# A change to a kernel

A Trainium2 kernel in Tile for eight cores. Each change is traced through the code before it is run; then its result is given, and at the end why.

## The inputs

From the reference program:

~~~python
D_MODEL = 2048
BATCH = 1
SEQ = 256
DEPTH = 1
MIX_W = D_MODEL // 2
DIFF_HEADS = 8
DIFF_HEAD_DIM = MIX_W // DIFF_HEADS // 2
DIFF_V_DIM = 2 * DIFF_HEAD_DIM
CONV_CH = MIX_W
CONV_WIDTH = 31
RET_HEADS = 8
RET_HEAD_DIM = MIX_W // RET_HEADS
N_BRANCH = 3
XATTN_HEADS = 4
XATTN_HEAD_DIM = D_MODEL // XATTN_HEADS
MEM_TOKENS = 256
FFN_HIDDEN = -(-8 * D_MODEL // (3 * 256)) * 256
ROPE_THETA = 10000.0
Q_BLOCK = 128
RET_CHUNK = 128
EPS = 1e-6
NEG_INF = -1e30
IN_SPLITS = [MIX_W, MIX_W, MIX_W,
             2 * CONV_CH,
             MIX_W, MIX_W, MIX_W, MIX_W,
             N_BRANCH * D_MODEL]
IN_COLS = sum(IN_SPLITS)
kernel_name = "hybrid_diffattn_conformer_retention_block"
_drawn_inputs = setup_float32
def setup_float32(seed: int = 0) -> dict:
    key = jax.random.key(0)
    ks = jax.random.split(key, 24)
    f32 = jnp.float32
    def nrm(k, shape, fan_in):
        return jax.random.normal(k, shape, f32) * fan_in ** -0.5
    def gain(k, shape):
        return 1.0 + 0.02 * jax.random.normal(k, shape, f32)
    return {
        "x": jax.random.normal(ks[0], (BATCH, SEQ, D_MODEL), f32),
        "mem": jax.random.normal(ks[1], (BATCH, MEM_TOKENS, D_MODEL), f32),
        "norm_mix": gain(ks[2], (DEPTH, D_MODEL)),
        "w_in": nrm(ks[3], (DEPTH, D_MODEL, IN_COLS), D_MODEL),
        "diff_lambda": 0.1 * jax.random.normal(ks[4], (DEPTH, 4, DIFF_HEAD_DIM), f32),
        "diff_subln": gain(ks[5], (DEPTH, DIFF_V_DIM)),
        "conv_w": nrm(ks[6], (DEPTH, CONV_WIDTH, CONV_CH), CONV_WIDTH),
        "conv_b": 0.02 * jax.random.normal(ks[7], (DEPTH, CONV_CH), f32),
        "conv_ln_g": gain(ks[8], (DEPTH, CONV_CH)),
        "conv_ln_b": 0.02 * jax.random.normal(ks[9], (DEPTH, CONV_CH), f32),
        "ret_gn_g": gain(ks[10], (DEPTH, MIX_W)),
        "w_branch": nrm(ks[11], (DEPTH, N_BRANCH, MIX_W, D_MODEL), MIX_W),
        "w_out": nrm(ks[12], (DEPTH, D_MODEL, D_MODEL), D_MODEL),
        "norm_xattn": gain(ks[13], (DEPTH, D_MODEL)),
        "norm_mem": gain(ks[14], (DEPTH, D_MODEL)),
        "xattn_wq": nrm(ks[15], (DEPTH, D_MODEL, D_MODEL), D_MODEL),
        "xattn_wkv": nrm(ks[16], (DEPTH, D_MODEL, 2 * D_MODEL), D_MODEL),
        "xattn_wo": nrm(ks[17], (DEPTH, D_MODEL, D_MODEL), D_MODEL),
        "norm_ffn": gain(ks[18], (DEPTH, D_MODEL)),
        "ffn_w13": nrm(ks[19], (DEPTH, D_MODEL, 2 * FFN_HIDDEN), D_MODEL),
        "ffn_w2": nrm(ks[20], (DEPTH, FFN_HIDDEN, D_MODEL), FFN_HIDDEN),
        "norm_final": gain(ks[21], (D_MODEL,)),
    }
def setup_float32(seed=0):
    import zlib
    import numpy as np
    out = dict(_drawn_inputs(seed))
    spreads = {}
    factors = {'norm_mix': 2.689,
     'diff_lambda': 8.0,
     'diff_subln': 5.912,
     'conv_b': 4.267,
     'conv_ln_g': 8.0,
     'conv_ln_b': 8.0,
     'ret_gn_g': 8.0,
     'norm_xattn': 8.0,
     'norm_mem': 8.0,
     'norm_ffn': 12.021,
     'norm_final': 7.615}
    for name, (base, spread) in spreads.items():
        noise = np.random.default_rng([zlib.crc32(name.encode()), seed]).standard_normal(out[name].shape)
        drawn = base * np.exp(spread * noise) if base else spread * noise
        out[name] = __import__('jax').numpy.asarray(drawn.astype(out[name].dtype))
    for name, factor in factors.items():
        out[name] = (out[name] * factor).astype(out[name].dtype)
    return out
def setup_inputs():
    return {k: jnp.asarray(v).astype(jnp.bfloat16) for k, v in setup_float32(0).items()}
~~~

## The kernel

This version passes the check below. Parts that the changes do not touch are left out, as marked.

~~~python
import math
import numpy as np
import ml_dtypes
import concourse.bass as bass
import concourse.tile as tile
from concourse import mybir
from concourse.replica_groups import get_cc_xor_peer_info
BF = mybir.dt.bfloat16
HF = mybir.dt.float16
F32 = mybir.dt.float32
ALU = mybir.AluOpType
ACTF = mybir.ActivationFunctionType
AX = mybir.AxisListType
GROUPS = [list(range(8))]
CORES = ("core_a", "core_b", "hbm")
EPS = 1e-6
HID = 704
def input_shard_spec():
    return {
        "conv_w": (None, None, CORES),
        "conv_b": (None, CORES),
        "conv_ln_g": (None, CORES),
# ... lines 23 to 32 left out
def _tables():
    def bf(a):
        return np.asarray(a, np.float32).astype(ml_dtypes.bfloat16)
    ident = np.eye(128, dtype=np.float32)
    def rot(half, blocks):
        p = np.zeros((128, 128), np.float32)
        size = 2 * half
        for b in range(blocks):
            for i in range(half):
                p[b * size + i + half, b * size + i] = -1.0
                p[b * size + i, b * size + i + half] = 1.0
        return p
    mask = np.where(np.arange(128)[None, :] <= np.arange(128)[:, None], 0.0, -1e30)
    t = np.arange(256, dtype=np.float32)
# ... lines 47 to 63 left out
    dec *= 128 ** -0.5
    return bf(ident), packed, trig, dec.reshape(1024, 256).astype(np.float16)
def kernel(tc, ins, outs):
    nc = tc.nc
# ... lines 68 to 79 left out
    OFF = {'wca': 0, 'wcb': 4096, 'wrq': 8192, 'wrk': 12288, 'wtk': 16384, 'wdq': 28672, 'wdk': 32768, 'wg0': 36864, 'wg1': 45056, 'wg2': 53248, 'w13': 0, 'aa0': 45056, 'wkv': 61440, 'wo': 61440, 'gfin': 69632, 'aT0': 73728, 'aT1': 75264, 'wb': 77824, 'aa1': 77824, 'xt': 90112, 'memt': 90112, 'x1a0': 90112, 'x1a1': 94336, 'diag': 98560, 'mT': 98560, 'oa0': 98560, 'oa1': 102656, 'xT': 106752, 'o0': 106752, 'o1': 110848, 'wq': 114944, 'wout': 131328, 'w2': 114944, 'x_junk': 139520, 'm_junk': 151808, 'yall': 139520, 'x2a0': 139520, 'x2a1': 143744, 'mga0': 151808, 'mga1': 156032, 'cst': 151808, 'csta': 153856, 'fa0': 151808, 'fa1': 156032, 'tabs': 77824, 'packed': 164352, 'x10': 164352, 'x11': 165376, 'mgd0': 166400, 'rgs': 167168, 'yc': 168192, 'u': 169216, 'rq_o': 169792, 'rk_o': 170304, 'dq_o': 170816, 'dk_o': 171328, 'x20': 167168, 'x21': 168192, 'x2h0': 169216, 'x2h1': 169728, 'x2l0': 170240, 'x2l1': 170752, 'oT0': 171264, 'x1p0': 57344, 'x1p1': 57888, 'x2p0': 58432, 'x2p1': 58976, 'fp0': 59520, 'fp1': 60064, 'fact0': 90112, 'fth00': 98560, 'fth01': 99968, 'fact1': 94336, 'fth10': 101376, 'fth11': 102784, 'cmu': 155904, 'xn': 114944, 'mn': 0, 'kh': 160256, 'vh': 162304, 'wsrc': 151808}
    from contextlib import ExitStack
    with ExitStack() as st:
        P_ = st.enter_context(tc.tile_pool(name="main", bufs=1))
        BIG = st.enter_context(tc.tile_pool(name="big", bufs=1))
        class P:
            @staticmethod
            def tile(shape, dtype, name):
                if name in OFF:
                    return BIG.tile(shape, dtype, name=name, offset=OFF[name])
                return P_.tile(shape, dtype, name=name)
        st.enter_context(tc.manual_schedule(engines={mybir.EngineType.PE, mybir.EngineType.Pool}))
        WK = st.enter_context(tc.tile_pool(name="wk", bufs=2))
        nhalf = P.tile([128, 4], F32, name="nhalf")
        nc.gpsimd.memset(nhalf[:], -0.5)
        def rsq(dst, src):
            nc.gpsimd.tensor_tensor(dst, src, nhalf[0:src.shape[0], 0:src.shape[1]], op=ALU.pow)
        PS = st.enter_context(tc.tile_pool(name="ps", bufs=1, space=bass.MemoryType.PSUM))
        def psA(shape, name, dtype=F32):
            return PS.tile(shape, dtype, name=name, tag="A", bufs=4)
        def psB(shape, name, dtype=F32):
            return PS.tile(shape, dtype, name=name, tag="B", bufs=2)
        def psC(shape, name, dtype=F32):
            return PS.tile(shape, dtype, name=name, tag="C", bufs=2)
        loads = []
        depth = [3]
        def load(dst, src):
            d = nc.sync.dma_start(out=dst, in_=src)
            if len(loads) >= depth[0]:
                tc.add_manual_dep(
                    d.ins, loads[-depth[0]].ins.name,
                    mybir.DependencyInfo(mybir.DependencyClass.Sync, mybir.DependencyReason.DATA),
                    reason="pace",
                )
            loads.append(d)
            return d
        xt = P.tile([128, 2, 2048], BF, name="xt")
        for t in range(2):
            load(xt[:, t, :], x[0, t * 128:(t + 1) * 128, :])
        ident = P.tile([128, 128], BF, name="ident")
        nc.scalar.dma_start(out=ident[:], in_=ident_d[:, :])
        gv = P.tile([32, 128], BF, name="gv")
        nc.scalar.dma_start(out=gv[0:16, :], in_=ins["norm_mix"][0, :].rearrange("(k p) -> k p", p=128))
        nc.scalar.dma_start(out=gv[16:32, :], in_=ins["norm_mem"][0, :].rearrange("(k p) -> k p", p=128))
        def colload(dst, col0, width, halves=2):
            ks = 16 // halves
            for hh in range(halves):
                load(
                    dst[:, hh * ks:(hh + 1) * ks, :],
                    w_in[0, hh * ks * 128:(hh + 1) * ks * 128, bass.ds(pid * width + col0, width)]
                    .rearrange("(k p) c -> p k c", p=128),
                )
        wca = P.tile([128, 16, 128], BF, name="wca"); colload(wca[:], 3072, 128)
        wcb = P.tile([128, 16, 128], BF, name="wcb"); colload(wcb[:], 4096, 128)
        wg = []
        def gload(b):
            w_ = P.tile([128, 16, 256], BF, name=f"wg{b}")
            colload(w_[:], 9216 + b * 2048, 256)
            wg.append(w_)
        gload(0)
        sv = P.tile([40, 128], BF, name="sv")
# ... lines 141 to 148 left out
        packed = P.tile([128, 384], BF, name="packed")
        nc.sync.dma_start(out=packed[:], in_=packed_d[:, :])
        rotd, rotr, mask = packed[:, 0:128], packed[:, 128:256], packed[:, 256:384]
        wrq = P.tile([128, 16, 128], BF, name="wrq"); colload(wrq[:], 5120, 128)
        tabs = P.tile([128, 4, 256], HF, name="tabs")
        nc.sync.dma_start(out=tabs[:].rearrange("p a b -> p (a b)"), in_=trig_d[:, :])
        wrk = P.tile([128, 16, 128], BF, name="wrk"); colload(wrk[:], 6144, 128)
        dec = P.tile([128, 256], HF, name="dec")
        nc.sync.dma_start(out=dec[:], in_=dec_d[bass.ds(pid * 128, 128), :])
        dl = P.tile([128, 4, 64], BF, name="dl")
# ... lines 159 to 163 left out
        wtk = P.tile([128, 16, 384], BF, name="wtk")
        colload(wtk[:, :, 0:128], 7168, 128)
        colload(wtk[:, :, 128:256], 8192, 128)
        colload(wtk[:, :, 256:384], 2048, 128)
        wdq = P.tile([128, 16, 128], BF, name="wdq"); colload(wdq[:], 0, 128)
        wdk = P.tile([128, 16, 128], BF, name="wdk"); colload(wdk[:], 1024, 128)
        def rms_norm(src, name, dve_tiles=0):
            ss = P.tile([128, 2], F32, name=f"{name}_ss")
            rc = P.tile([128, 2], F32, name=f"{name}_rc")
            s2 = P.tile([128, 2], F32, name=f"{name}_s2")
            junk = P.tile([128, 2048], BF, name=f"{name}_junk")
            sn = P.tile([128, 2, 2048], HF, name=f"{name}n")
            for t in range(2):
                if t < dve_tiles:
                    nc.scalar.activation(junk[:, 0:1024], src[:, t, 0:1024], ACTF.Square, scale=2048 ** -0.5, accum_out=ss[:, t:t + 1])
                    nc.vector.scalar_tensor_tensor(junk[:, 1024:2048], in0=src[:, t, 1024:2048], scalar=1.0 / 2048, in1=src[:, t, 1024:2048],
                                                   op0=ALU.mult, op1=ALU.mult, accum_out=s2[:, t:t + 1])
                    nc.vector.tensor_scalar(rc[:, t:t + 1], ss[:, t:t + 1], s2[:, t:t + 1], EPS, op0=ALU.add, op1=ALU.add)
                else:
                    nc.scalar.activation(junk[:], src[:, t, :], ACTF.Square, scale=2048 ** -0.5, accum_out=ss[:, t:t + 1])
                    nc.vector.tensor_scalar(rc[:, t:t + 1], ss[:, t:t + 1], EPS, None, op0=ALU.add)
                rsq(rc[:, t:t + 1], rc[:, t:t + 1])
                nc.vector.tensor_scalar(sn[:, t, :], src[:, t, :], rc[:, t:t + 1], None, op0=ALU.mult)
            return sn, rc
        def rms_T(sn, gsl, name):
            sT = P.tile([128, 16, 256], HF, name=f"{name}T")
            for g4 in range(4):
                p = psA([128, 4, 256], f"{name}_tp{g4}", HF)
                for t in range(2):
                    for kk in range(4):
                        k = g4 * 4 + kk
                        nc.tensor.transpose(p[:, kk, t * 128:(t + 1) * 128], sn[:, t, k * 128:(k + 1) * 128], ident16[:])
                if g4 % 2 == 0:
                    nc.vector.tensor_tensor(
                        sT[:, g4 * 4:g4 * 4 + 4, :], p[:],
                        gcol[:, gsl + g4 * 4:gsl + g4 * 4 + 4].unsqueeze(2).broadcast_to([128, 4, 256]), op=ALU.mult)
                else:
                    for kk in range(4):
                        k = g4 * 4 + kk
                        nc.scalar.activation(sT[:, k, :], p[:, kk, :], ACTF.Copy, scale=gcol[:, gsl + k:gsl + k + 1])
            return sT
        ident16 = P.tile([128, 128], HF, name="ident16")
        nc.gpsimd.tensor_copy(ident16[:], ident[:])
        wsrc = P.tile([128, 256], HF, name="wsrc")
        nc.vector.memset(wsrc[:], 0.0)
        def warm(n, name):
            p = psC([128, 256], name)
            for i in range(n):
                nc.tensor.matmul(p[:], lhsT=wsrc[:, 0:128], rhs=wsrc[:], start=True, stop=True)
        warm(40, "warm0")
        xn, rx = rms_norm(xt, "x", 1)
        gcol = P.tile([128, 32], F32, name="gcol")
        pt = psC([128, 32], "pt_g", BF)
        nc.tensor.transpose(pt[:], gv[:], ident[0:32, 0:32])
        nc.vector.tensor_copy(gcol[:], pt[:])
        xT = rms_T(xn, 0, "x")
        gload(2)
        memt = P.tile([128, 2, 2048], BF, name="memt")
        for t in range(2):
            load(memt[:, t, :], mem[0, t * 128:(t + 1) * 128, :])
        xs = P.tile([128, 2, 256], BF, name="xs")
        load(xs[:], x[0, :, bass.ds(pid * 256, 256)].rearrange("(t p) c -> p t c", p=128))
        wkv = P.tile([128, 16, 512], BF, name="wkv")
# ... lines 227 to 229 left out
        wb = P.tile([128, 3, 8, 256], BF, name="wb")
        for b in range(3):
            load(wb[:, b], ins["w_branch"][0, b, :, :].rearrange("(k p) c -> p k c", p=128))
        def kload(dst, src, pieces=2):
            ks = 16 // pieces
            for hh in range(pieces):
                load(dst[:, hh * ks:(hh + 1) * ks, :],
                     src[hh * ks * 128:(hh + 1) * ks * 128, :].rearrange("(k p) c -> p k c", p=128))
        wout = P.tile([128, 16, 256], BF, name="wout"); kload(wout[:], ins["w_out"][0, :, :])
        wq = P.tile([128, 16, 512], BF, name="wq"); kload(wq[:], ins["xattn_wq"][0, :, :], 4)
        class Exchange:
            def __init__(self, outs, stream):
                self.ctx = tc.collective(replica_groups=GROUPS, shared_outs=outs, sems=len(outs), stream=stream)
                self.cc = self.ctx.__enter__()
            def gather(self, i, dst, src):
                inc = self.cc.remote_dma_broadcast_einops(dst, src, remote_sem=self.cc.sems[i], repeat="R p f -> S p R f")
                self.cc.wait_inc(self.cc.sems[i], inc, acquire=[dst])
            def swap(self, i, dst, mine):
                for arm in tc.SwitchCoreId([mybir.EngineType.Pool], n=128):
                    par = arm.logical % 2
                    peer = get_cc_xor_peer_info(arm.logical, 1)
                    self.cc.remote_dma(dst[:, par], mine, remote_sem=self.cc.sems[i], pid=peer.peer_pid,
                                       routing_id=peer.peer_routing_id, dma_engine_mask=peer.peer_dma_mask)
                    self.cc.wait_inc(self.cc.sems[i], bin(peer.peer_dma_mask).count("1"), acquire=[dst[:, 1 - par]])
            def close(self):
                self.ctx.__exit__(None, None, None)
        def projT(w_, c0, name):
            p = psA([128, 256], name)
            for k in range(16):
                nc.tensor.matmul(p[:], lhsT=w_[:, k, c0:c0 + 128], rhs=xT[:, k, :], start=k == 0, stop=k == 15)
            return p
        def rope_raw(p, name):
            raw = WK.tile([128, 256], HF, name=f"{name}_raw", tag="b", bufs=5)
            nc.scalar.copy(raw[:], p[:])
            return raw
        def rope_fin(p, raw, rotm, ti, name):
            pr_ = psB([128, 256], f"{name}_rot")
            nc.tensor.matmul(pr_[:], lhsT=rotm, rhs=raw[:], start=True, stop=True)
            t1 = WK.tile([128, 256], F32, name=f"{name}_t1", tag="f", bufs=10)
            nc.vector.tensor_tensor(t1[:], p[:], tabs[:, ti, :], op=ALU.mult)
            t2 = WK.tile([128, 256], F32, name=f"{name}_t2", tag="f", bufs=10)
            nc.vector.tensor_tensor(t2[:], pr_[:], tabs[:, ti + 1, :], op=ALU.mult)
            o = P.tile([128, 256], HF, name=f"{name}_o")
            nc.vector.tensor_tensor(o[:], t1[:], t2[:], op=ALU.add)
            return o
        pca = projT(wca, 0, "pca")
        can = WK.tile([128, 256], F32, name="can", tag="f", bufs=10)
        nc.scalar.activation(can[:], pca[:], ACTF.Copy, scale=0.5)
        pcb = projT(wcb, 0, "pcb")
        cth = WK.tile([128, 256], F32, name="cth", tag="f", bufs=10)
        nc.scalar.activation(cth[:], pcb[:], ACTF.Tanh, scale=0.5)
        u = P.tile([128, 286], HF, name="u")
        nc.vector.memset(u[:, 0:30], 0.0)
        nc.vector.scalar_tensor_tensor(u[:, 30:286], in0=cth[:], scalar=1.0, in1=can[:], op0=ALU.add, op1=ALU.mult)
        gth = P.tile([128, 3, 2, 256], HF, name="gth")
        def gate(b, c):
            p = projT(wg[b], c * 128, f"pg{b}{c}")
            nc.scalar.activation(gth[:, b, c, :], p[:], ACTF.Tanh, scale=0.5)
        gate(0, 0)
        scol = P.tile([128, 40], F32, name="scol")
# ... lines 290 to 292 left out
        lnh = P.tile([128, 2], F32, name="lnh")
        nc.vector.tensor_scalar_mul(lnh[:], scol[:, 32:34], 0.5)
        sub8 = P.tile([128, 1], F32, name="sub8")
        nc.vector.tensor_scalar_mul(sub8[:], scol[:, 35:36], 0.8)
        identf = P.tile([128, 128], F32, name="identf")
        nc.gpsimd.tensor_copy(identf[:], ident[:])
        ones = P.tile([128, 128], BF, name="ones")
        nc.gpsimd.memset(ones[:], 1.0)
        onesf = P.tile([128, 128], F32, name="onesf")
        nc.gpsimd.memset(onesf[:], 1.0)
        lp = P.tile([128, 2, 64], F32, name="lp")
        nc.vector.tensor_tensor(lp[:], dl[:, 0::2, :], dl[:, 1::2, :], op=ALU.mult)
        ls = P.tile([128, 2], F32, name="ls")
        nc.vector.tensor_reduce(ls[:], lp[:], axis=AX.X, op=ALU.add)
        le = P.tile([128, 2], F32, name="le")
        nc.scalar.activation(le[:], ls[:], ACTF.Exp)
        nlam = P.tile([128, 1], F32, name="nlam")
        nc.vector.scalar_tensor_tensor(nlam[:], in0=le[:, 1:2], scalar=-0.2, in1=le[:, 0:1], op0=ALU.add, op1=ALU.subtract)
        diag = P.tile([128, 31, 128], BF, name="diag")
# ... lines 312 to 314 left out
        gate(0, 1)
        prq = projT(wrq, 0, "prq")
        rqraw = rope_raw(prq, "rq")
        pconv = psB([128, 256], "pconv")
        for k in range(31):
            nc.tensor.matmul(pconv[:], lhsT=diag[:, k, :], rhs=u[:, k:k + 256], start=k == 0, stop=k == 30)
        yc = P.tile([128, 256], F32, name="yc")
        nc.vector.tensor_scalar(yc[:], pconv[:], scol[:, 31:32], None, op0=ALU.add)
        ycb = WK.tile([128, 2, 256], HF, name="ycb", bufs=1)
        nc.scalar.activation(ycb[:, 0, :], pconv[:], ACTF.Identity, bias=scol[:, 31:32])
        nc.scalar.activation(ycb[:, 1, :], pconv[:], ACTF.Square, bias=scol[:, 31:32])
        rqT = rope_fin(prq, rqraw, rotr, 2, "rq")
        prk = projT(wrk, 0, "prk")
        rkraw = rope_raw(prk, "rk")
        pst = psB([128, 4], "pst")
        for i in range(4):
            nc.tensor.matmul(pst[:, i:i + 1], lhsT=ycb[:, i // 2, (i % 2) * 128:(i % 2 + 1) * 128], rhs=ones[:, 0:1], start=True, stop=True)
        cst = P.tile([128, 4], F32, name="cst")
        nc.vector.tensor_copy(cst[:], pst[:])
        csta = P.tile([128, 8, 4], F32, name="csta")
# ... lines 335 to 337 left out
        rv = P.tile([128, 2, 128], HF, name="rv")
        dv = P.tile([128, 2, 128], HF, name="dv")
        rgs = P.tile([128, 2, 128], F32, name="rgs")
        def tk(t):
            p = psA([128, 384], f"ptk{t}")
            for k in range(16):
                nc.tensor.matmul(p[:], lhsT=xT[:, k, t * 128:(t + 1) * 128], rhs=wtk[:, k, :], start=k == 0, stop=k == 15)
            nc.vector.tensor_copy(rv[:, t, :], p[:, 0:128])
            nc.scalar.copy(dv[:, t, :], p[:, 256:384])
            th = WK.tile([128, 128], F32, name=f"rgth{t}", tag="rgth")
            nc.scalar.activation(th[:], p[:, 128:256], ACTF.Tanh, scale=0.5)
            nc.vector.scalar_tensor_tensor(rgs[:, t, :], in0=th[:], scalar=1.0, in1=p[:, 128:256], op0=ALU.add, op1=ALU.mult)
        yrT = P.tile([128, 256], HF, name="yrT")
        def ret_scores(t):
            sc = []
            for kb in range(t + 1):
                p = psB([128, 128], f"prs{t}{kb}")
                nc.tensor.matmul(p[:], lhsT=rkT[:, kb * 128:(kb + 1) * 128], rhs=rqT[:, t * 128:(t + 1) * 128], start=True, stop=True)
                s_ = WK.tile([128, 128], HF, name=f"rsc{t}{kb}", tag=f"rsc{kb}")
                d0 = 0 if kb == t else 128
                nc.vector.tensor_tensor(s_[:], p[:], dec[:, d0:d0 + 128], op=ALU.mult)
                sc.append(s_)
            return sc
        def ret_out(t, sc):
            py = psB([128, 128], f"pry{t}")
            for kb in range(t + 1):
                nc.tensor.matmul(py[:], lhsT=sc[kb][:], rhs=rv[:, kb, :], start=kb == 0, stop=kb == t)
            bs = WK.tile([128, 6], F32, name=f"rbs{t}", tag="rbs")
            nc.vector.bn_stats(bs[:], py[:])
            ba = WK.tile([128, 2], F32, name=f"rba{t}", tag="rba")
            nc.vector.bn_aggr(ba[:], bs[:])
            rs = WK.tile([128, 1], F32, name=f"rrs{t}", tag="rrs")
            nc.vector.tensor_scalar(rs[:], ba[:, 1:2], EPS, None, op0=ALU.add)
            rsq(rs[:], rs[:])
            yn = WK.tile([128, 128], F32, name=f"ryn{t}", tag="ryn")
            nc.vector.tensor_scalar(yn[:], py[:], ba[:, 0:1], rs[:], op0=ALU.subtract, op1=ALU.mult)
            yb_ = WK.tile([128, 128], HF, name=f"ryb{t}", tag="ryb")
            nc.vector.scalar_tensor_tensor(yb_[:], in0=yn[:], scalar=0.5, in1=rgs[:, t, :], op0=ALU.mult, op1=ALU.mult)
            return yb_
        def ret_T(t, yb_):
            pT = psC([128, 128], f"pryT{t}", HF)
            nc.tensor.transpose(pT[:], yb_[:], ident16[:])
            nc.scalar.activation(yrT[:, t * 128:(t + 1) * 128], pT[:], ACTF.Copy, scale=scol[:, 34:35])
        gate(1, 0)
        rkT = rope_fin(prk, rkraw, rotr, 2, "rk")
        gate(1, 1)
        tk(0)
        tk(1)
        yall = P.tile([128, 3, 8, 256], HF, name="yall")
        PAIR = [P.tile([128, 2, 2, 256], HF, name=n) for n in ("kh", "vh")]
        kvs = P.tile([128, 4, 256], HF, name="kvs")
        xy = Exchange([yall[:, 0], yall[:, 1], yall[:, 2], PAIR[0][:], PAIR[1][:]], "y")
        rsc0 = ret_scores(0)
        mn, rm = rms_norm(memt, "m")
        pdq = projT(wdq, 0, "pdq")
        dqraw = rope_raw(pdq, "dq")
        rsc1 = ret_scores(1)
        csm = WK.tile([128, 4], F32, name="csm")
        nc.vector.tensor_reduce(csm[:], csta[:].rearrange("p r f -> p f r"), axis=AX.X, op=ALU.add)
        nc.vector.tensor_scalar(csm[:], csm[:], 1.0 / 1024, None, op0=ALU.mult)
        cm2 = WK.tile([128, 2], F32, name="cm2")
        nc.vector.tensor_tensor(cm2[:], csm[:, 0:2], csm[:, 0:2], op=ALU.mult)
        nc.vector.tensor_tensor(csm[:, 2:4], csm[:, 2:4], cm2[:], op=ALU.subtract)
        nc.vector.tensor_scalar(csm[:, 2:4], csm[:, 2:4], 0.0, EPS, op0=ALU.max, op1=ALU.add)
        rsq(csm[:, 2:4], csm[:, 2:4])
        ryb0 = ret_out(0, rsc0)
        pdk = projT(wdk, 0, "pdk")
        dkraw = rope_raw(pdk, "dk")
        ryb1 = ret_out(1, rsc1)
        dqT = rope_fin(pdq, dqraw, rotd, 0, "dq")
        gate(2, 0)
        dkT = rope_fin(pdk, dkraw, rotd, 0, "dk")
        ret_T(0, ryb0)
        gate(2, 1)
        ret_T(1, ryb1)
        xy.gather(2, yall[:, 2], yrT[:])
        yaT = P.tile([128, 256], HF, name="yaT")
        def diff_scores(t):
            kw = (t + 1) * 128
            ps = []
            for m in range(2):
                p = psB([128, 256], f"pds{t}{m}")
                sl = slice(m * 64, m * 64 + 64)
                if t == 1:
                    nc.tensor.matmul(p[:, 0:128], lhsT=dqT[sl, 128:256], rhs=dkT[sl, 0:128], start=True, stop=True)
                nc.tensor.matmul(p[:, t * 128:kw], lhsT=dqT[sl, t * 128:kw], rhs=dkT[sl, t * 128:kw], start=True, stop=False)
                nc.tensor.matmul(p[:, t * 128:kw], lhsT=ident[:], rhs=mask, start=False, stop=True)
                ps.append(p)
            es, coef = [], []
            for m in range(2):
                p = ps[m]
                mx = WK.tile([128, 1], F32, name=f"dmx{t}{m}", tag=f"dmx{m}")
                nc.vector.tensor_reduce(mx[:], p[:, 0:kw], axis=AX.X, op=ALU.max)
                nc.vector.tensor_scalar_mul(mx[:], mx[:], -0.125)
                e = WK.tile([128, 256], F32, name=f"de{t}{m}", tag="f", bufs=10)
                sm = WK.tile([128, 1], F32, name=f"dsm{t}{m}", tag=f"dsm{m}")
                nc.scalar.activation(e[:, 0:kw], p[:, 0:kw], ACTF.Exp, bias=mx[:], scale=0.125, accum_out=sm[:])
                nc.vector.reciprocal(sm[:], sm[:])
                es.append(e)
                coef.append(sm)
            nc.vector.tensor_tensor(coef[1][:], coef[1][:], nlam[:], op=ALU.mult)
            nc.vector.tensor_scalar(es[1][:, 0:kw], es[1][:, 0:kw], coef[1][:], None, op0=ALU.mult)
            w_ = WK.tile([128, 256], HF, name=f"dw{t}", tag="b", bufs=5)
            nc.vector.scalar_tensor_tensor(w_[:, 0:kw], in0=es[0][:, 0:kw], scalar=coef[0][:], in1=es[1][:, 0:kw], op0=ALU.mult, op1=ALU.add)
            return w_
        def diff_T(t, w_):
            kw = (t + 1) * 128
            pT = psC([128, 256], f"pdwT{t}", HF)
            for kb in range(t + 1):
                nc.tensor.transpose(pT[:, kb * 128:(kb + 1) * 128], w_[:, kb * 128:(kb + 1) * 128], ident16[:])
            wT = WK.tile([128, 256], HF, name=f"dwT{t}", tag="b", bufs=5)
            nc.vector.tensor_copy(wT[:, 0:kw], pT[:, 0:kw])
            return wT
        def diff_out(t, wT):
            py = psB([128, 128], f"pdy{t}")
            for kb in range(t + 1):
                nc.tensor.matmul(py[:], lhsT=wT[:, kb * 128:(kb + 1) * 128], rhs=dv[:, kb, :], start=kb == 0, stop=kb == t)
            jk = WK.tile([128, 128], F32, name=f"djk{t}", tag="djk")
            s2 = WK.tile([128, 1], F32, name=f"ds2{t}", tag="ds2")
            nc.scalar.activation(jk[:], py[:], ACTF.Square, accum_out=s2[:])
            nc.vector.tensor_scalar(s2[:], s2[:], 1.0 / 128, EPS, op0=ALU.mult, op1=ALU.add)
            rsq(s2[:], s2[:])
            yn = WK.tile([128, 128], HF, name=f"dyn{t}", tag="dyn")
            nc.vector.tensor_scalar(yn[:], py[:], s2[:], None, op0=ALU.mult)
            return yn
        def diff_fin(t, yn):
            pT2 = psC([128, 128], f"pdyT{t}", HF)
            nc.tensor.transpose(pT2[:], yn[:], ident16[:])
            nc.scalar.activation(yaT[:, t * 128:(t + 1) * 128], pT2[:], ACTF.Copy, scale=sub8[:])
        def own_half(i):
            nc.vector.tensor_copy(PAIR[i][:, bass.ds(pid_dve % 2, 1)].rearrange("p r a b -> p (r a b)"),
                                  kvs[:, 2 * i:2 * i + 2, :].rearrange("p a b -> p (a b)"))
        def kv_k(c):
            p = psA([128, 256], f"pk{c}")
            for k in range(16):
                nc.tensor.matmul(p[:], lhsT=wkv[:, k, c * 128:(c + 1) * 128], rhs=mT[:, k, :], start=k == 0, stop=k == 15)
            nc.vector.tensor_copy(kvs[:, c, :], p[:])
        def kv_v(t):
            p = psA([128, 256], f"pv{t}")
            for k in range(16):
                nc.tensor.matmul(p[:], lhsT=mT[:, k, t * 128:(t + 1) * 128], rhs=wkv[:, k, 256:512], start=k == 0, stop=k == 15)
            nc.scalar.copy(kvs[:, 2 + t, :], p[:])
        dw0 = diff_scores(0)
        pcs = psB([128, 512], "pcs")
        for i in range(4):
            nc.tensor.matmul(pcs[:, i * 128:(i + 1) * 128], lhsT=csm[:, i:i + 1].broadcast_to([128, 128]), rhs=identf[:], start=True, stop=True)
        cmu = P.tile([128, 2, 256], F32, name="cmu")
        nc.scalar.copy(cmu[:].rearrange("p a b -> p (a b)"), pcs[:])
        ycn = WK.tile([128, 256], F32, name="ycn", tag="f", bufs=10)
        nc.vector.tensor_tensor(ycn[:], yc[:], cmu[:, 0, :], op=ALU.subtract)
        nc.vector.tensor_tensor(ycn[:], ycn[:], cmu[:, 1, :], op=ALU.mult)
        zh = WK.tile([128, 256], F32, name="zh", tag="f", bufs=10)
        nc.vector.tensor_scalar(zh[:], ycn[:], lnh[:, 0:1], lnh[:, 1:2], op0=ALU.mult, op1=ALU.add)
        zth = WK.tile([128, 256], F32, name="zth", tag="f", bufs=10)
        nc.scalar.activation(zth[:], zh[:], ACTF.Tanh)
        ybT = P.tile([128, 256], HF, name="ybT")
        nc.vector.scalar_tensor_tensor(ybT[:], in0=zth[:], scalar=1.0, in1=zh[:], op0=ALU.add, op1=ALU.mult)
        xy.gather(1, yall[:, 1], ybT[:])
        mT = rms_T(mn, 16, "m")
        kv_k(0)
        dw1 = diff_scores(1)
        wT0 = diff_T(0, dw0)
        kv_k(1)
        xy.swap(3, PAIR[0], kvs[:, 0:2, :])
        yn0 = diff_out(0, wT0)
        wT1 = diff_T(1, dw1)
        kv_v(0)
        yn1 = diff_out(1, wT1)
        diff_fin(0, yn0)
        kv_v(1)
        diff_fin(1, yn1)
        xy.gather(0, yall[:, 0], yaT[:])
        xy.swap(4, PAIR[1], kvs[:, 2:4, :])
        xy.close()
        w13 = P.tile([128, 16, 2 * HID], BF, name="w13")
        for hh in range(8):
# ... lines 514 to 518 left out
        PW = 264
        def pack_pre(pay, val, gcols, name, scale=None):
            sq = WK.tile([128, 2, 128], BF, name=f"{name}_sq", tag="b", bufs=5)
            nc.scalar.activation(sq[:], val, ACTF.Square)
            for c in range(2):
                if scale is None:
                    nc.vector.tensor_scalar(pay[:, c * 128:(c + 1) * 128], val[:, c, :], gcols[:, c:c + 1], None, op0=ALU.mult)
                else:
                    nc.vector.scalar_tensor_tensor(pay[:, c * 128:(c + 1) * 128], in0=val[:, c, :], scalar=gcols[:, c:c + 1], in1=scale, op0=ALU.mult, op1=ALU.mult)
            return sq
        def pack_post(pay, sq, name):
            p = psB([128, 1], f"{name}_ps")
            for c in range(2):
                nc.tensor.matmul(p[:], lhsT=sq[:, c, :], rhs=ones[:, 0:1], start=c == 0, stop=c == 1)
            nc.vector.tensor_copy(pay[:, 256:258].bitcast(F32), p[:])
        def branch(t):
            ts_ = slice(t * 128, (t + 1) * 128)
            ms = []
            for b in (1, 2, 0):
# ... lines 538 to 541 left out
                m = WK.tile([128, 2, 128], F32, name=f"mg{t}{b}", tag="f", bufs=10)
                nc.vector.scalar_tensor_tensor(m[:], in0=gth[:, b, :, ts_], scalar=1.0, in1=p[:], op0=ALU.add, op1=ALU.mult)
                ms.append(m)
            nc.vector.tensor_tensor(ms[0][:], ms[0][:], ms[1][:], op=ALU.add)
            mg = P.tile([128, 2, 128], HF, name=f"mgd{t}")
            nc.vector.tensor_tensor(mg[:], ms[0][:], ms[2][:], op=ALU.add)
            xm.gather(t, mga[t][:], mg[:].rearrange("p a b -> p (a b)"))
        def wout_mm(t, mga, mid=None):
            ts_ = slice(t * 128, (t + 1) * 128)
            p = psA([128, 2, 128], f"pwo{t}")
            for c in range(2):
# ... lines 553 to 556 left out
            x1 = P.tile([128, 2, 128], F32, name=f"x1{t}")
            nc.vector.scalar_tensor_tensor(x1[:], in0=p[:], scalar=0.5, in1=xres[:, :, ts_], op0=ALU.mult, op1=ALU.add)
            pay = P.tile([128, PW], HF, name=f"x1p{t}")
            nc.vector.memset(pay[:, 256:PW], 0.0)
            sq = pack_pre(pay, x1, scol[:, 36:38], f"x1{t}", rxm[:, ts_])
            return x1, pay, sq
        def x1_send(t, pay, sq):
            pack_post(pay, sq, f"x1{t}")
            x1x.gather(t, x1a[t][:].bitcast(F32), pay[:].bitcast(F32))
        def q_mm(t, x1a):
# ... lines 567 to 571 left out
            qT = WK.tile([128, 4, 64], HF, name=f"qT{t}", tag="b", bufs=5)
            nc.scalar.copy(qT[:], pq[:])
            ss = WK.tile([128, 1], F32, name=f"xss{t}", tag="xss")
# ... lines 575 to 578 left out
            sc = WK.tile([64, 1], F32, name=f"xsc{t}", tag="xsc")
# ... lines 580 to 582 left out
        def scores(t, qT, sc):
# ... lines 584 to 586 left out
            mx = WK.tile([64, 1], F32, name=f"xmx{t}", tag="xmx")
            nc.vector.tensor_reduce(mx[:], p[:], axis=AX.X, op=ALU.max)
            nc.vector.scalar_tensor_tensor(mx[:], in0=mx[:], scalar=-1.0, in1=sc[:], op0=ALU.mult, op1=ALU.mult)
            e = WK.tile([64, 256], F32, name=f"xe{t}", tag="f", bufs=10)
            sm = WK.tile([64, 1], F32, name=f"xsm{t}", tag="xsm")
            nc.scalar.activation(e[:], p[:], ACTF.Exp, bias=mx[:], scale=sc[:], accum_out=sm[:])
            nc.vector.reciprocal(sm[:], sm[:])
            pn = WK.tile([64, 256], HF, name=f"xpn{t}", tag="b", bufs=5)
            nc.vector.tensor_scalar(pn[:], e[:], sm[:], None, op0=ALU.mult)
            return pn
        def pT_(t, pn):
            pT = psC([128, 2, 64], f"pxT{t}", HF)
            for mt in range(2):
                nc.tensor.transpose(pT[:, mt, :], pn[:, mt * 128:(mt + 1) * 128], ident16[0:64, 0:64])
            wT = WK.tile([128, 2, 64], HF, name=f"xwT{t}", tag="b", bufs=5)
            nc.vector.tensor_copy(wT[:], pT[:])
            return wT
        def pv(t, wT):
            po = psB([128, 4, 64], f"pxo{t}")
            for d in range(4):
                for mt in range(2):
                    nc.tensor.matmul(po[:, d, :], lhsT=PAIR[1][:, d // 2, mt, (d % 2) * 128:(d % 2 + 1) * 128], rhs=wT[:, mt, :], start=mt == 0, stop=mt == 1)
            oT = P.tile([128, 4, 64], HF, name=f"oT{t}")
            nc.vector.tensor_copy(oT[:], po[:])
            ox.gather(t, oa[t][:].rearrange("p r a b -> p r (a b)"), oT[:].rearrange("p a b -> p (a b)"))
        def wo_mm(t, oa, x1, mid=None):
# ... lines 613 to 620 left out
            x2 = P.tile([128, 2, 128], F32, name=f"x2{t}")
            nc.vector.tensor_tensor(x2[:], p[:], x1[:], op=ALU.add)
            pay = P.tile([128, PW], BF, name=f"x2p{t}")
# ... lines 624 to 626 left out
        def x2_send(t, x2, pay, sq):
            pack_post(pay, sq, f"x2{t}")
            x2x.gather(t, x2a[t][:].bitcast(F32), pay[:].bitcast(F32))
            hi = P.tile([128, 2, 128], BF, name=f"x2h{t}")
            nc.scalar.copy(hi[:], x2[:])
            lo = P.tile([128, 2, 128], BF, name=f"x2l{t}")
            nc.vector.tensor_tensor(lo[:], x2[:], hi[:], op=ALU.subtract)
            return x2a[t], hi, lo
        def ffn1(t, x2a, mid=None):
            ss = WK.tile([128, 1], F32, name=f"fss{t}", tag="fss")
            nc.vector.tensor_reduce(ss[:], x2a[:, :, 256:258].bitcast(F32).rearrange("p r o -> p (r o)"), axis=AX.X, op=ALU.add)
            r = WK.tile([128, 2], F32, name=f"fr{t}", tag="fr")
# ... lines 639 to 641 left out
            act = P.tile([128, 768], BF, name=f"fact{t}")
            nc.vector.memset(act[:, HID:768], 0.0)
            for hh in range(2):
# ... lines 645 to 653 left out
                th = P.tile([128, 352], F32, name=f"fth{t}{hh}")
# ... lines 655 to 658 left out
        def act_send(t, act):
            aT = P.tile([128, 6, 128], BF, name=f"aT{t}")
            pT = psC([128, 6, 128], f"pfT{t}", BF)
            for j in range(6):
                nc.tensor.transpose(pT[:, j, :], act[:, j * 128:(j + 1) * 128], ident[:])
            nc.vector.tensor_copy(aT[:, 0:3, :], pT[:, 0:3, :])
            nc.scalar.copy(aT[:, 3:6, :], pT[:, 3:6, :])
            ax.gather(t, aa[t][:].rearrange("p r a b -> p r (a b)"), aT[:].rearrange("p a b -> p (a b)"))
        def ffn2(t, aa, hi, lo, mid=None):
# ... lines 668 to 676 left out
            pay = P.tile([128, PW], BF, name=f"fp{t}")
            nc.vector.memset(pay[:, 256:PW], 0.0)
            nc.vector.tensor_tensor(pay[:, 0:256], p[:], gfin[:], op=ALU.mult)
            jk = WK.tile([128, 256], F32, name=f"fjk{t}", tag="f", bufs=10)
            nc.scalar.activation(jk[:], p[:], ACTF.Square, accum_out=pay[:, 256:258].bitcast(F32))
            final[0].gather(t, fa[t][:].bitcast(F32), pay[:].bitcast(F32))
            ss = WK.tile([128, 1], F32, name=f"gss{t}", tag="gss")
# ... lines 684 to 686 left out
            o = P.tile([128, 8, 256], BF, name=f"o{t}")
# ... lines 688 to 692 left out
        sel = P.tile([128, 64], F32, name="sel")
        nc.vector.tensor_copy(sel[:], identf[:, bass.ds((pid_dve % 2) * 64, 64)])
        rcm = P.tile([128, 2], F32, name="rcm")
        nc.vector.tensor_scalar_min(rcm[:], rx[:], 1.0)
        rc2 = P.tile([128, 2], F32, name="rc2")
        nc.vector.tensor_tensor(rc2[:], rcm[:], rcm[:], op=ALU.mult)
        rce = P.tile([128, 2], F32, name="rce")
# ... lines 700 to 704 left out
        rxm = P.tile([128, 256], F32, name="rxm")
        nc.vector.tensor_copy(rxm[:], pb[:])
        xres = P.tile([128, 2, 256], F32, name="xres")
# ... lines 708 to 712 left out
        mga = [P.tile([128, 8, 256], HF, name=f"mga{t}") for t in range(2)]
# ... lines 714 to 720 left out
        x1a = [P.tile([128, 8, PW], HF, name=f"x1a{t}") for t in range(2)]
        x1x = Exchange([x1a[0][:], x1a[1][:]], "x")
        def send1(t):
            x1_send(t, x1s[t][1], x1s[t][2])
        x1s[0] = wout_mm(0, mga[0])
        x1s[1] = wout_mm(1, mga[1], lambda: send1(0))
        wo = P.tile([128, 16, 256], BF, name="wo"); kload(wo[:], ins["xattn_wo"][0, :, :])
        send1(1)
        x1x.close()
        oa = [P.tile([128, 8, 4, 64], HF, name=f"oa{t}") for t in range(2)]
# ... lines 731 to 743 left out
        x2a = [P.tile([128, 8, PW], BF, name=f"x2a{t}") for t in range(2)]
        x2x = Exchange([x2a[0][:], x2a[1][:]], "x")
        def send2(t):
            r2[t] = x2_send(t, *x2s[t])
# ... lines 748 to 751 left out
        gfin = P.tile([128, 256], BF, name="gfin")
        w2 = P.tile([128, 8, 6, 256], BF, name="w2")
# ... lines 754 to 761 left out
        aa = [P.tile([128, 8, 6, 128], BF, name=f"aa{t}") for t in range(2)]
# ... lines 763 to 765 left out
        fa = [P.tile([128, 8, PW], BF, name=f"fa{t}") for t in range(2)]
        final = []
        def send3():
            act_send(1, act1)
            ax.close()
            final.append(Exchange([fa[0][:], fa[1][:]], "x"))
# ... lines 772 to 775 left out
~~~

## The check

Each version is built for the chip and then run in the instruction-level simulator with its race detector on. The run must end, and the outputs must be finite and agree with the reference within bounds. A version can fail by a data race, a semaphore race, a deadlock, NaN or inf, wrong values, a read of memory that it has not written, or a refusal by the build. The simulator fills memory that was never written with NaN and refuses most reads of bytes that still belong to an earlier tile. Tile gives a tile its slot at its first write; tiles of one tag take their slots in the order in which the code first writes them, while other ready work may be reordered; a deadlock over slots is found when the kernel is built.

## Change 1, to the kernel above

~~~diff
--- before.py
+++ after.py
@@ -88,7 +88,7 @@
                 if name in OFF:
                     return BIG.tile(shape, dtype, name=name, offset=OFF[name])
                 return P_.tile(shape, dtype, name=name)
-        st.enter_context(tc.manual_schedule(engines={mybir.EngineType.PE, mybir.EngineType.Pool}))
+        st.enter_context(tc.manual_schedule(engines={mybir.EngineType.PE, mybir.EngineType.Pool, mybir.EngineType.DVE, mybir.EngineType.Activation}))
         WK = st.enter_context(tc.tile_pool(name="wk", bufs=2))
         nhalf = P.tile([128, 4], F32, name="nhalf")
         nc.gpsimd.memset(nhalf[:], -0.5)
@@ -167,27 +167,34 @@
         colload(wtk[:, :, 256:384], 2048, 128)
         wdq = P.tile([128, 16, 128], BF, name="wdq"); colload(wdq[:], 0, 128)
         wdk = P.tile([128, 16, 128], BF, name="wdk"); colload(wdk[:], 1024, 128)
-        def rms_norm(src, name, dve_tiles=0):
-            ss = P.tile([128, 2], F32, name=f"{name}_ss")
-            rc = P.tile([128, 2], F32, name=f"{name}_rc")
-            s2 = P.tile([128, 2], F32, name=f"{name}_s2")
-            junk = P.tile([128, 2048], BF, name=f"{name}_junk")
-            sn = P.tile([128, 2, 2048], HF, name=f"{name}n")
-            for t in range(2):
-                if t < dve_tiles:
-                    nc.scalar.activation(junk[:, 0:1024], src[:, t, 0:1024], ACTF.Square, scale=2048 ** -0.5, accum_out=ss[:, t:t + 1])
+        class Norm:
+            def __init__(self, src, name, dve_tiles=0):
+                self.src, self.dve_tiles = src, dve_tiles
+                self.ss = P.tile([128, 2], F32, name=f"{name}_ss")
+                self.rc = P.tile([128, 2], F32, name=f"{name}_rc")
+                self.s2 = P.tile([128, 2], F32, name=f"{name}_s2")
+                self.junk = P.tile([128, 2048], BF, name=f"{name}_junk")
+                self.out = P.tile([128, 2, 2048], HF, name=f"{name}n")
+            def squares(self, t):
+                src, junk = self.src, self.junk
+                c = slice(t, t + 1)
+                if t < self.dve_tiles:
+                    nc.scalar.activation(junk[:, 0:1024], src[:, t, 0:1024], ACTF.Square, scale=2048 ** -0.5, accum_out=self.ss[:, c])
                     nc.vector.scalar_tensor_tensor(junk[:, 1024:2048], in0=src[:, t, 1024:2048], scalar=1.0 / 2048, in1=src[:, t, 1024:2048],
-                                                   op0=ALU.mult, op1=ALU.mult, accum_out=s2[:, t:t + 1])
-                    nc.vector.tensor_scalar(rc[:, t:t + 1], ss[:, t:t + 1], s2[:, t:t + 1], EPS, op0=ALU.add, op1=ALU.add)
+                                                   op0=ALU.mult, op1=ALU.mult, accum_out=self.s2[:, c])
                 else:
-                    nc.scalar.activation(junk[:], src[:, t, :], ACTF.Square, scale=2048 ** -0.5, accum_out=ss[:, t:t + 1])
-                    nc.vector.tensor_scalar(rc[:, t:t + 1], ss[:, t:t + 1], EPS, None, op0=ALU.add)
-                rsq(rc[:, t:t + 1], rc[:, t:t + 1])
-                nc.vector.tensor_scalar(sn[:, t, :], src[:, t, :], rc[:, t:t + 1], None, op0=ALU.mult)
-            return sn, rc
-        def rms_T(sn, gsl, name):
-            sT = P.tile([128, 16, 256], HF, name=f"{name}T")
-            for g4 in range(4):
+                    nc.scalar.activation(junk[:], src[:, t, :], ACTF.Square, scale=2048 ** -0.5, accum_out=self.ss[:, c])
+            def rstd(self, t):
+                c = slice(t, t + 1)
+                if t < self.dve_tiles:
+                    nc.vector.tensor_scalar(self.rc[:, c], self.ss[:, c], self.s2[:, c], EPS, op0=ALU.add, op1=ALU.add)
+                else:
+                    nc.vector.tensor_scalar(self.rc[:, c], self.ss[:, c], EPS, None, op0=ALU.add)
+                rsq(self.rc[:, c], self.rc[:, c])
+            def scale(self, t):
+                nc.vector.tensor_scalar(self.out[:, t, :], self.src[:, t, :], self.rc[:, t:t + 1], None, op0=ALU.mult)
+        def rms_T(sT, sn, gsl, name, groups=range(4)):
+            for g4 in groups:
                 p = psA([128, 4, 256], f"{name}_tp{g4}", HF)
                 for t in range(2):
                     for kk in range(4):
@@ -201,7 +208,6 @@
                     for kk in range(4):
                         k = g4 * 4 + kk
                         nc.scalar.activation(sT[:, k, :], p[:, kk, :], ACTF.Copy, scale=gcol[:, gsl + k:gsl + k + 1])
-            return sT
         ident16 = P.tile([128, 128], HF, name="ident16")
         nc.gpsimd.tensor_copy(ident16[:], ident[:])
         wsrc = P.tile([128, 256], HF, name="wsrc")
@@ -211,12 +217,18 @@
             for i in range(n):
                 nc.tensor.matmul(p[:], lhsT=wsrc[:, 0:128], rhs=wsrc[:], start=True, stop=True)
         warm(40, "warm0")
-        xn, rx = rms_norm(xt, "x", 1)
+        xnorm = Norm(xt, "x", 1)
+        xn, rx = xnorm.out, xnorm.rc
+        for t in range(2):
+            xnorm.squares(t)
+            xnorm.rstd(t)
+            xnorm.scale(t)
         gcol = P.tile([128, 32], F32, name="gcol")
         pt = psC([128, 32], "pt_g", BF)
         nc.tensor.transpose(pt[:], gv[:], ident[0:32, 0:32])
         nc.vector.tensor_copy(gcol[:], pt[:])
-        xT = rms_T(xn, 0, "x")
+        xT = P.tile([128, 16, 256], HF, name="xT")
+        rms_T(xT, xn, 0, "x")
         gload(2)
         memt = P.tile([128, 2, 2048], BF, name="memt")
         for t in range(2):
@@ -369,6 +381,8 @@
             rs = WK.tile([128, 1], F32, name=f"rrs{t}", tag="rrs")
             nc.vector.tensor_scalar(rs[:], ba[:, 1:2], EPS, None, op0=ALU.add)
             rsq(rs[:], rs[:])
+            return py, ba, rs
+        def ret_norm(t, py, ba, rs):
             yn = WK.tile([128, 128], F32, name=f"ryn{t}", tag="ryn")
             nc.vector.tensor_scalar(yn[:], py[:], ba[:, 0:1], rs[:], op0=ALU.subtract, op1=ALU.mult)
             yb_ = WK.tile([128, 128], HF, name=f"ryb{t}", tag="ryb")
@@ -388,10 +402,6 @@
         kvs = P.tile([128, 4, 256], HF, name="kvs")
         xy = Exchange([yall[:, 0], yall[:, 1], yall[:, 2], PAIR[0][:], PAIR[1][:]], "y")
         rsc0 = ret_scores(0)
-        mn, rm = rms_norm(memt, "m")
-        pdq = projT(wdq, 0, "pdq")
-        dqraw = rope_raw(pdq, "dq")
-        rsc1 = ret_scores(1)
         csm = WK.tile([128, 4], F32, name="csm")
         nc.vector.tensor_reduce(csm[:], csta[:].rearrange("p r f -> p f r"), axis=AX.X, op=ALU.add)
         nc.vector.tensor_scalar(csm[:], csm[:], 1.0 / 1024, None, op0=ALU.mult)
@@ -400,17 +410,28 @@
         nc.vector.tensor_tensor(csm[:, 2:4], csm[:, 2:4], cm2[:], op=ALU.subtract)
         nc.vector.tensor_scalar(csm[:, 2:4], csm[:, 2:4], 0.0, EPS, op0=ALU.max, op1=ALU.add)
         rsq(csm[:, 2:4], csm[:, 2:4])
-        ryb0 = ret_out(0, rsc0)
+        pdq = projT(wdq, 0, "pdq")
+        dqraw = rope_raw(pdq, "dq")
+        rsc1 = ret_scores(1)
+        ro0 = ret_out(0, rsc0)
         pdk = projT(wdk, 0, "pdk")
         dkraw = rope_raw(pdk, "dk")
-        ryb1 = ret_out(1, rsc1)
+        ryb0 = ret_norm(0, *ro0)
+        ro1 = ret_out(1, rsc1)
+        mnorm = Norm(memt, "m")
+        mnorm.squares(0)
+        mnorm.squares(1)
         dqT = rope_fin(pdq, dqraw, rotd, 0, "dq")
         gate(2, 0)
+        ryb1 = ret_norm(1, *ro1)
         dkT = rope_fin(pdk, dkraw, rotd, 0, "dk")
         ret_T(0, ryb0)
-        gate(2, 1)
         ret_T(1, ryb1)
         xy.gather(2, yall[:, 2], yrT[:])
+        gate(2, 1)
+        mnorm.rstd(0)
+        mnorm.rstd(1)
+        mnorm.scale(0)
         yaT = P.tile([128, 256], HF, name="yaT")
         def diff_scores(t):
             kw = (t + 1) * 128
@@ -423,18 +444,25 @@
                 nc.tensor.matmul(p[:, t * 128:kw], lhsT=dqT[sl, t * 128:kw], rhs=dkT[sl, t * 128:kw], start=True, stop=False)
                 nc.tensor.matmul(p[:, t * 128:kw], lhsT=ident[:], rhs=mask, start=False, stop=True)
                 ps.append(p)
-            es, coef = [], []
+            es, coef, mxs = [], [], []
             for m in range(2):
                 p = ps[m]
                 mx = WK.tile([128, 1], F32, name=f"dmx{t}{m}", tag=f"dmx{m}")
                 nc.vector.tensor_reduce(mx[:], p[:, 0:kw], axis=AX.X, op=ALU.max)
+                mxs.append(mx)
+            for m in range(2):
+                p, mx = ps[m], mxs[m]
                 nc.vector.tensor_scalar_mul(mx[:], mx[:], -0.125)
                 e = WK.tile([128, 256], F32, name=f"de{t}{m}", tag="f", bufs=10)
                 sm = WK.tile([128, 1], F32, name=f"dsm{t}{m}", tag=f"dsm{m}")
                 nc.scalar.activation(e[:, 0:kw], p[:, 0:kw], ACTF.Exp, bias=mx[:], scale=0.125, accum_out=sm[:])
-                nc.vector.reciprocal(sm[:], sm[:])
                 es.append(e)
                 coef.append(sm)
+            return es, coef
+        def diff_weights(t, es, coef):
+            kw = (t + 1) * 128
+            for m in range(2):
+                nc.vector.reciprocal(coef[m][:], coef[m][:])
             nc.vector.tensor_tensor(coef[1][:], coef[1][:], nlam[:], op=ALU.mult)
             nc.vector.tensor_scalar(es[1][:, 0:kw], es[1][:, 0:kw], coef[1][:], None, op0=ALU.mult)
             w_ = WK.tile([128, 256], HF, name=f"dw{t}", tag="b", bufs=5)
@@ -457,6 +485,8 @@
             nc.scalar.activation(jk[:], py[:], ACTF.Square, accum_out=s2[:])
             nc.vector.tensor_scalar(s2[:], s2[:], 1.0 / 128, EPS, op0=ALU.mult, op1=ALU.add)
             rsq(s2[:], s2[:])
+            return py, s2
+        def diff_norm(t, py, s2):
             yn = WK.tile([128, 128], HF, name=f"dyn{t}", tag="dyn")
             nc.vector.tensor_scalar(yn[:], py[:], s2[:], None, op0=ALU.mult)
             return yn
@@ -477,12 +507,16 @@
             for k in range(16):
                 nc.tensor.matmul(p[:], lhsT=mT[:, k, t * 128:(t + 1) * 128], rhs=wkv[:, k, 256:512], start=k == 0, stop=k == 15)
             nc.scalar.copy(kvs[:, 2 + t, :], p[:])
-        dw0 = diff_scores(0)
+        d0 = diff_scores(0)
         pcs = psB([128, 512], "pcs")
         for i in range(4):
             nc.tensor.matmul(pcs[:, i * 128:(i + 1) * 128], lhsT=csm[:, i:i + 1].broadcast_to([128, 128]), rhs=identf[:], start=True, stop=True)
         cmu = P.tile([128, 2, 256], F32, name="cmu")
         nc.scalar.copy(cmu[:].rearrange("p a b -> p (a b)"), pcs[:])
+        mnorm.scale(1)
+        dw0 = diff_weights(0, *d0)
+        mT = P.tile([128, 16, 256], HF, name="mT")
+        rms_T(mT, mnorm.out, 16, "m", (0, 1))
         ycn = WK.tile([128, 256], F32, name="ycn", tag="f", bufs=10)
         nc.vector.tensor_tensor(ycn[:], yc[:], cmu[:, 0, :], op=ALU.subtract)
         nc.vector.tensor_tensor(ycn[:], ycn[:], cmu[:, 1, :], op=ALU.mult)
@@ -493,20 +527,23 @@
         ybT = P.tile([128, 256], HF, name="ybT")
         nc.vector.scalar_tensor_tensor(ybT[:], in0=zth[:], scalar=1.0, in1=zh[:], op0=ALU.add, op1=ALU.mult)
         xy.gather(1, yall[:, 1], ybT[:])
-        mT = rms_T(mn, 16, "m")
+        rms_T(mT, mnorm.out, 16, "m", (2, 3))
+        wT0 = diff_T(0, dw0)
+        d1 = diff_scores(1)
         kv_k(0)
-        dw1 = diff_scores(1)
-        wT0 = diff_T(0, dw0)
+        dw1 = diff_weights(1, *d1)
+        do0 = diff_out(0, wT0)
+        wT1 = diff_T(1, dw1)
         kv_k(1)
         xy.swap(3, PAIR[0], kvs[:, 0:2, :])
-        yn0 = diff_out(0, wT0)
-        wT1 = diff_T(1, dw1)
+        yn0 = diff_norm(0, *do0)
+        do1 = diff_out(1, wT1)
+        diff_fin(0, yn0)
         kv_v(0)
-        yn1 = diff_out(1, wT1)
-        diff_fin(0, yn0)
-        kv_v(1)
+        yn1 = diff_norm(1, *do1)
         diff_fin(1, yn1)
         xy.gather(0, yall[:, 0], yaT[:])
+        kv_v(1)
         xy.swap(4, PAIR[1], kvs[:, 2:4, :])
         xy.close()
         w13 = P.tile([128, 16, 2 * HID], BF, name="w13")
~~~

### Trace

1. Hunks in order.
   - `manual_schedule` now also names DVE and Activation, so these two queues run in code order.
   - `rms_norm` becomes class `Norm` with `squares`, `rstd`, `scale`; tiles `_ss`, `_rc`, `_s2`, `_junk`, `n` keep their names.
   - `rms_T` takes `sT` and `groups`; the tag A tiles are `{name}_tp{g4}`.
   - The x norm is called in pieces; `xT` is created outside.
   - `ret_out` is split; `ret_norm` later reads `py` (tag B).
   - The `csm` chain moves before the m norm; `pdq`, `pdk`, `ret_*`, `mnorm.*` and `gate(2,1)` are reordered.
   - `diff_scores` is split from `diff_weights`, and `diff_out` from `diff_norm` (tag B, tags `f`, `b`, `dmx`, `dsm`, `ds2`).
   - `mT` is created outside and filled in groups (0,1), then (2,3).
   - The tail reorders `kv_k`, `kv_v`, `diff_*`, `gather(0)` and `swap(4)`.

2. New names. `Norm.squares` writes `self.ss[:, c]`, and for t < dve_tiles also `self.s2[:, c]`. `rstd` reads `s2` under the same test, so for "x" t=0 reads both, t=1 only `ss`; for "m" (`dve_tiles=0`) `s2` is never read. `xn, rx = xnorm.out, xnorm.rc` serves `rms_T` and `rcm`. `rm` and `mn` vanish; no printed line uses them afterwards, since `rms_T` takes `mnorm.out`. The global `d0` does not touch the local `d0` of `ret_scores`. Operands are those of the old instructions on the same engines.

3. Can code order on four queues lock over tag B (2 slots)? Allocations in order:
   - `pconv`, `rq_rot`, `pst`, `rk_rot`, `prs00`, `prs10`, `prs11` are each read before the second following allocation.
   - `pry0` is held until `ret_norm(0, *ro0)`, which stands before `ro1 = ret_out(1, rsc1)`. `pry1` is then held until `ret_norm(1)`; between, `dq_rot` takes the other slot. `dk_rot` comes after `ret_norm(1)`.
   - `pds00`, `pds01` are both live, and both `Exp` reads are inside `diff_scores(0)`; `pcs` follows. `cmu` reads `pcs` before `pds10`.
   - `pds10`, `pds11` are released by their `Exp` before `pdy0`; `yn0 = diff_norm(0, *do0)` precedes `pdy1`.
   Never more than two are live, and each needed release precedes the request in code.

4. Tag A (4 slots). `pdq` lives until `rope_fin(pdq...)`, `pdk` until `rope_fin(pdk...)`; `pg20` between is read at once. The peak is three. `pg21`, then `m_tp0` to `m_tp3`, then `pk0`, `pk1`, `pv0`, `pv1` are each read right after they are written. Tag C: `pryT0`, `pryT1`, `pdwT0`, `pdwT1`, `pdyT0`, `pdyT1`, each with its reader on the following line. A closed ring in both.

5. SBUF tags. `f` (10): `can`, `cth`, eight `t1`/`t2` of rq, rk, dq, dk make ten. `de00`, `de01` are 11 and 12 and want the slots of `can` and `cth`, last read by `u`, long before. `ycn`, `zh`, `zth` take rq's pair and rk's first; `de10`, `de11` follow on rk's second and dq's first; all were read in `rope_fin`. `b` (5): rq, rk, dq, dk raws, `dw0`; then `dwT0` on rq's raw, `dw1` on rk's, `dwT1` on dq's, each read by its rotation matmul earlier. `dsm{m}`, `dmx{m}`, `rrs`, `rba`, `ds2` have two buffers and two tiles each by t.

6. Overlays by offset: does an overlay write come before the last read of the old tile in code order? `m_junk` is 151808 to 155904 and covers `csta` at 153856 and `cst` at 151808. The last read of `csta` is `tensor_reduce(csm[:], csta[:]...`. With Act and DVE in code order, the old sequence would have put `mnorm.squares` ahead of that read, although on different queues. The new code places the `csm` chain first and `mnorm.squares(0)` well after. So Act's wait is met by an earlier DVE instruction, closed by that reduce.

7. More overlays.
   - `mn` 0 to 8192 lies on `wca`, `wcb`; first write `mnorm.scale(0)`, last reads `pca`, `pcb`.
   - `mT` 98560 to 106752 lies on `diag` (7936 bytes); `diag` ends with `pconv`, and `xT` starts exactly at 106752.
   - `cmu` at 155904 begins where `m_junk` ends.
   - `memt` lies on `xt`, last read by `xnorm.scale(1)`.
   - `wb` 77824 lies on `tabs` (2048 bytes), yet its load stands in code before `rope_fin`. That load sits on the SP queue, and what waits behind it is `wout`, `wq`, later `w13`. Does anything up to `dkT` need these? `memt`, `xs`, `wkv`, `wdq`, `wdk` are loaded before `wb`; the m norm needs only `memt`. No cycle.
   - `wq` on `xn`: `xn` ends in the x `rms_T`.
   - Later tiles: `x10` on `packed` (mask last read in `diff_scores(1)`), `mga1` on `cmu`, `oT0` on `dq_o`/`dk_o`, `x20` on `rgs`; all are written after `xy.close()`.

8. mT partial fill. Groups (0,1) run after `mnorm.scale(0)` and `mnorm.scale(1)`, so each transpose reads written halves of `sn`. Groups (2,3) precede `kv_k(0)`, whose k=0..15 reads all of `mT`. Group parity still picks DVE for 0, 2 and Act for 1, 3. `gcol` was written before the x transposes. Every byte has a writer.

9. Norm dependencies across queues. `mnorm.squares` is on Act; `rstd` is on DVE then Pool `rsq`; `scale` is on DVE. Code order: squares(0), squares(1), ..., `gather(2)`, rstd(0), rstd(1), scale(0), ..., scale(1). Could Pool sit in the `gather(2)` wait while `rsq` behind it is needed for that gather? `yrT` depends on `ret_T`, whose `rsq` calls stand before the gather. Each peer sends its own `gather(2)` at the same place, so none depends on the m norm.

10. Exchange order on Pool: old 2, 1, 3, 0, 4; new 2, 1, 3, 0, 4. Semaphores `cc.sems[i]` are one per index, each with a single wait. Sources: `swap(3)` follows `kv_k(0)` and `kv_k(1)`; `gather(0)` follows both `diff_fin`; `swap(4)` follows `kv_v(0)` and `kv_v(1)`. `kvs` halves 0:2 and 2:4 are disjoint, so `kv_v(0)` after `swap(3)` does not touch its source. No increment changes its wait.

11. Softmax split. `diff_scores` keeps `mx` per m in separate tags, scales by -0.125 before `Exp` reads it as bias, and `diff_weights` takes reciprocals of `coef[m]`, which is `sm`. `coef[1]` times `nlam` follows. Same arithmetic. `ret_norm` uses the same `ba`, `rs`, `rgs`. `csm` is read by the `pcs` matmuls later than its `rsq`; its tag holds one tile.

12. The rest in code order. `branch`, `q_mm`, `scores`, `wo_mm`, `ffn1`, `ffn2` are partly left out, so their DVE and Act order cannot be checked in full. In the printed parts (`x1_send`, `pT_`, `pv`, `act_send`) each reader follows its writer and the slots are freed promptly. Code order closes no cycle where every dependency points backward, and in the printed lines it does, apart from the load of `wb` traced in step 7.

13. Weighing. No fault was found. The riskiest access is Act's write of `m_junk` over `csta` now that both queues are fixed; the `csm` reduce standing ahead of `mnorm.squares(0)` closes it. Second is `pry1` held across `dq_rot` with two B slots, closed by `ret_norm(0)` before `ro1`. The remaining doubt is a slot cycle in unprinted lines. The forecast is a pass.

Verdict before the run: it passes the check (chance of passing: 87 in 100).

### Result

The version passed the check.

## Why change 1 passed

A near version deadlocked:

~~~text
concourse.bass_interp.DeadlockException: Deadlock detected!
Tile dq_rot_716 (needed by I-717, InstMatmult from kernel.py::279) is waiting for a slot of tag 'B' of pool 'ps' (bufs=2); all of that tag's slots are held by pry0_671, pry1_699.
Tile wb_293 (needed by I-294, InstDMACopy from kernel.py::107) is waiting for a slot of tag 'offset=77824 bytes=12288 bufs=1 align_bytes=32' of pool 'big' (bufs=1); live tiles on the bytes of that tag's free slots: tabs_147.
If the tiles on a line above must be live at the same time, raise bufs= for their tag or give some of them another tag.
[cut]
~~~

From that version to this one:

~~~diff
--- before.py
+++ after.py
@@ -417,4 +417,5 @@
         pdk = projT(wdk, 0, "pdk")
         dkraw = rope_raw(pdk, "dk")
+        ryb0 = ret_norm(0, *ro0)
         ro1 = ret_out(1, rsc1)
         mnorm = Norm(memt, "m")
@@ -422,7 +423,6 @@
         mnorm.squares(1)
         dqT = rope_fin(pdq, dqraw, rotd, 0, "dq")
-        ryb0 = ret_norm(0, *ro0)
+        gate(2, 0)
         ryb1 = ret_norm(1, *ro1)
-        gate(2, 0)
         dkT = rope_fin(pdk, dkraw, rotd, 0, "dk")
         ret_T(0, ryb0)
~~~

The easiest place to break is tag B of pool `ps`, which has two slots, now that DVE also runs in code order. `ret_out` leaves `py` live, because its last reader, the subtract in `ret_norm`, is a separate call.

In the near version `ryb0 = ret_norm(0, *ro0)` came after `dqT = rope_fin(pdq, dqraw, rotd, 0, "dq")`. `pry0` and `pry1` then held both slots when the rotation matmul asked for `dq_rot`. On DVE, t2 of `rope_fin` reads that rotation, and it stood ahead of the `ret_norm` calls that would free a slot. This is the cycle behind "all of that tag's slots are held by pry0_671, pry1_699". The line about `wb` and `tabs` is likely a consequence: the stalled `rope_fin` calls still have to read `tabs`.

Here `ret_norm(0, *ro0)` precedes `ro1 = ret_out(1, rsc1)`. The last read of `pry0` therefore stands on DVE ahead of everything that waits for `dq_rot`, so a slot comes free for `dq_rot` even while `pry1` is live. `ret_norm(1, *ro1)` precedes the `rope_fin` of `pdk`.

The rule comes from the code (`bufs=2`, `manual_schedule`) and from the message: on an ordered queue, the reader that frees a slot must precede every instruction that depends on the next claimant of that slot. The simulator pass says nothing about the chip.

The trace in hindsight. Step 3 decided it: it placed `ret_norm(0)` before `ro1` and counted two live B tiles. Step 13 named the same line, but ranked it second behind `m_junk`.

Step 4's "The peak is three" counts what may be live, not what must be: t1 in `rope_fin(pdq...)` reads `pdq` before `gate(2, 0)` in code, so two tiles of tag A suffice. PE running ahead may hold three, still under four.

Step 10, "each with a single wait", is false: `wait_inc` by default executes no wait, and later accesses of the buffers in `acquire=` wait. Step 9's question about Pool sitting in the `gather(2)` wait therefore has no wait for the counts of the peers' gathers behind it; the send itself, which needs `yrT`, can hold Pool there.

Step 7's placing of the `wkv` load rests partly on left-out lines, and step 12 could not check the left-out bodies. The result settles that the build found no slot cycle there.

To carry over. When a function that fills a PSUM tile is split from the call that last reads it, and the reading engine is put in code order, list the tiles of that tag still live at each new allocation. Then check that the freeing call stands before every instruction on its queue that needs the new tile.
